# A change to a kernel

A Trainium2 kernel in raw Bass. Each change is traced through the code before it is run; then its result is given, and at the end why.

## The inputs

From the reference program:

~~~python
D_MODEL = 2048
BATCH = 1
SEQ = 256
DEPTH = 1
GRID_W = 64
CTX_LEN = 256
EPS = 1e-6
N_BRANCH = 3
N_MOD = 6
N_HEADS = 16
N_KV_HEADS = 4
HEAD_DIM = 128
GROUP = N_HEADS // N_KV_HEADS
ROPE_PAIRS = HEAD_DIM // 4
ROPE_THETA = 10000.0
Q_BLOCK = 128
Q_WIDTH = N_HEADS * HEAD_DIM
KV_WIDTH = N_KV_HEADS * HEAD_DIM
LRU_WIDTH = D_MODEL
LRU_BLOCKS = 16
LRU_BLOCK = LRU_WIDTH // LRU_BLOCKS
LRU_CONV = 4
LRU_C = 8.0
SC_WIDTH = D_MODEL
SC_CONV = 3
PEER_HEADS = 8
PEER_NKEYS = 128
PEER_EXPERTS = PEER_NKEYS * PEER_NKEYS
PEER_QDIM = 256
PEER_TOPK = 16
PEER_BLOCK = 64
IN_SPLITS = (Q_WIDTH, KV_WIDTH, KV_WIDTH, LRU_WIDTH, LRU_WIDTH, SC_WIDTH, SC_WIDTH, SC_WIDTH, N_BRANCH * D_MODEL)
IN_WIDTH = Q_WIDTH + 2 * KV_WIDTH + 2 * LRU_WIDTH + 3 * SC_WIDTH + N_BRANCH * D_MODEL
kernel_name = 'hybrid_dit_gqa_rglru_shortconv_peer'
~~~

The reference program's inputs, by name, type and shape:

~~~text
x: float32 [1, 256, 2048]
c: float32 [1, 2048]
ctx: float32 [1, 256, 2048]
c_ctx: float32 [2048]
w_mod: float32 [1, 2048, 12288]
b_mod: float32 [1, 12288]
norm_mix: float32 [1, 2048]
norm_ffn: float32 [1, 2048]
w_in: float32 [1, 2048, 19456]
q_norm: float32 [1, 128]
k_norm: float32 [1, 128]
lru_conv_w: float32 [1, 4, 2048]
lru_conv_b: float32 [1, 2048]
lru_wa: float32 [1, 2, 16, 128, 128]
lru_ba: float32 [1, 2, 2048]
lru_wx: float32 [1, 2, 16, 128, 128]
lru_bx: float32 [1, 2, 2048]
lru_lambda: float32 [1, 2, 2048]
sc_conv_w: float32 [1, 3, 2048]
sc_conv_b: float32 [1, 2048]
w_o_attn: float32 [1, 2048, 2048]
w_o_lru: float32 [1, 2048, 2048]
w_o_sc: float32 [1, 2048, 2048]
w_out: float32 [1, 2048, 2048]
peer_wq: float32 [1, 2048, 2048]
peer_k1: float32 [1, 8, 128, 128]
peer_k2: float32 [1, 8, 128, 128]
peer_u: float32 [1, 16384, 2048]
peer_v: float32 [1, 16384, 2048]
~~~

## The kernel

This version passes the check below. Parts that the changes do not touch are left out, as marked.

~~~python
import numpy as np
import concourse.bass as bass
from concourse import mybir
from contextlib import ExitStack
F32 = mybir.dt.float32
F32R = mybir.dt.float32r
U32 = mybir.dt.uint32
ALU = mybir.AluOpType
ACT = mybir.ActivationFunctionType
AX = mybir.AxisListType
P = 128
D = 2048
KT = D // P
T = 256
CW = 256
WIDE = 512
NW = D // WIDE
HK = KT // 2
NCH = D // CW
HEADS, KVH, HD = 16, 4, 128
GRID_W = 64
ROPE_PAIRS = HD // 4
EPS = 1e-6
LRU_TAPS, SC_TAPS = 4, 3
PH, NKEYS, TOPK = 8, 128, 16
EXPERTS = NKEYS * NKEYS
RING = 4
PIECE = HK // 2
SPLITS = 4
# ... lines 30 to 34 left out
MOD_H = 2 * 2 * NCH
LRU0 = MOD_H
# ... lines 37 to 62 left out
class Steps:
    def __init__(self, sem, names, primed=False):
        self.sem, self.names, self.ahead, self.next = sem, list(names), len(names) if primed else 0, 0
        assert len(set(self.names)) == len(self.names)
    def inc(self, name):
        assert self.names[self.next % len(self.names)] == name, (name, self.names[self.next % len(self.names)])
        self.next += 1
        return self.sem, 1
    def at(self, i, name):
        return self.sem, i * len(self.names) + (self.ahead + self.names.index(name) + 1)
ARENA = 212800
def build(nc, a_stream, a_params, a_consts, a_x, a_ctx, a_gates, a_gains, a_crow, a_wmod, a_bmod, a_gffn, a_keys, a_u, a_v, out):
    ctx = ExitStack()
    with ctx:
# ... lines 77 to 79 left out
        def sem(name):
            return ctx.enter_context(nc.semaphore(name))
        OFF = -(-nc.sbuf_base // 32) * 32
        ctx.enter_context(nc.sbuf_tensor("arena", [P, ARENA // 4 + 8], F32))
        def sb(name, offset, shape, dt=F32):
            size = int(np.prod(shape[1:])) * 4
            assert offset % 32 == 0 and offset + size <= ARENA, (name, offset, size)
            return nc.alloc_sbuf_tensor_at(name, shape, dt, offset=OFF + offset)
        HB = HK * CW * 4
        W = [sb(f"w{s}", s * HB, [P, HK, CW]) for s in range(RING)]
        R_SPLIT = RING * HB
        PB = PIECE * CW * 4
        wh = [sb(f"wh{i}", R_SPLIT + i * PB, [P, PIECE, CW], F32R) for i in range(SPLITS)]
        wl = [sb(f"wl{i}", R_SPLIT + (SPLITS + i) * PB, [P, PIECE, CW], F32R) for i in range(SPLITS)]
# ... lines 94 to 97 left out
        hc, hx = [[both[:, w, i, :, :] for i in (0, 1)] for w in (0, 1)]
        R_BR = 131072
        br = pair("br", R_BR)
        R_Y = 163840
        y = sb("y", R_Y, [P, 2, D])
# ... lines 103 to 106 left out
        R_D = R_C + 1312 + CCW * 4
        ones = sb("ones", R_D, [P, P])
        sT = sb("sT", R_D + 512, [P, KT, 2])
        mcol = sb("mcol", R_D + 640, [P, 2 * KT, 2])
        cof = sb("cof", R_D + 896, [P, 2, 2 * KT])
        tiny = sb("tiny", R_D + 1152, [P, 2])
        def pc(name, i=0, n=1):
            return par[:, PCOLS[name][0] + i:PCOLS[name][0] + i + n]
        ident = con[:, 0:P]
        cosq = con[:, P:P + T].rearrange("p (t d) -> p t d", t=2)
        sinq = con[:, P + T:P + 2 * T].rearrange("p (t d) -> p t d", t=2)
# ... lines 118 to 129 stand in the diff
        ub = sb("ub", o, [P, 2, 2 * T]); o += 4096
        tt_ = sb("tt", o, [P, 2, 2 * T]); o += 4096
        aa = sb("aa", o, [P, 2, 2 * T]); o += 4096
        sq = sb("sq", o, [P, 2, 2 * T]); o += 4096
        iu = sb("iu", o, [P, 2, 2 * T]); o += 4096
        hf = sb("hf", o, [P, 2 * T]); o += 2048
        hb = sb("hb", o, [P, 2 * T]); o += 2048
# ... lines 137 to 167 left out
        bias_ = sb("bias", o, [P, 4]); o += 32
# ... lines 169 to 182 left out
        NU, NV = 4, 8
        U = [sb(f"u{i}", R_HX + 16384 + 8192 * i, [P, D]) for i in range(NU)]
        V = [sb(f"v{i}", at, [P, D]) for i, at in enumerate(
# ... lines 186 to 219 left out
        ps = ctx.enter_context(nc.psum_tensor("ps", [P, 8, 2 * T], F32))
        arrived = [sem(f"arrived{s}") for s in range(RING)]
        piece_used = sem("piece_used")
        hi_done, lo_done = sem("hi_done"), sem("lo_done")
        apart_count = [sem("apart_dve"), sem("apart_pool")]
        par_in, xs_in = sem("par_in"), sem("xs_in")
        wg_in, x2_in, m_in = sem("wg_in"), sem("x2_in"), sem("m_in")
        mr_in = [sem(f"mr_in{i}") for i in range(NM)]
        products_done, m2_in = sem("products_done"), sem("m2_in")
        crow_in, brow_in, m_stored = sem("crow_in"), sem("brow_in"), sem("m_stored")
        rows_in = sem("rows_in")
# ... lines 231 to 247 stand in the diff
                   [f"{w}{b}" for w in ("r0_", "i0_", "r1_", "i1_", "t0_", "t1_", "e0_", "e1_", "sq")] + ([] if b else ["gs"])], primed=True)
        VT = Steps(sem("dve_taps"), [f"tap{b}{k}" for b in (0, 1) for k in range(4)], primed=True)
        VL = Steps(sem("dve_lru"), [w for b in (0, 1) for w in [f"{w}{b}" for w in ("iu", "rc", "n1", "n2")] + ([] if b else ["gp", "gx"])
                   + [f"{w}{b}" for w in ("a", "dq", "dr", "sf", "sc", "sx", "hs")] + ([] if b else ["gl"])
                   + [f"{w}{b}" for w in ("ly", "bh", "bl")]], primed=True)
        VZ = Steps(sem("dve_pad"), ["lru", "sc"])
        AO = [Steps(sem(f"act_out{b}"), ["sg"], primed=True) for b in range(3)]
        VO = [Steps(sem(f"dve_out{b}"), ["z"] + ["ya"] * (b > 0), primed=True) for b in range(3)]
# ... lines 256 to 258 left out
        AC = Steps(sem("act_silu"), ["sig"])
# ... lines 260 to 264 left out
        VK = Steps(sem("dve_keys"), ["ck", "sk0", "sk1", "cq", "sq0", "sq1", "ss", "rc", "n0", "g0", "n1", "g1"]
                   + [f"{w}{i}" for i in (2, 3) for w in ("n", "c", "s0", "s1", "a")])
        q_squared, q_rooted, q_turned, q_stored = (sem(f"q_{w}") for w in ("squared", "rooted", "turned", "stored"))
        VN = Steps(sem("dve_rope"), ["c0", "c1", "ss", "s00", "s01", "s10", "s11", "a0", "a1", "rc", "sc"])
        scored, p_turned, heads_done = sem("scored"), sem("p_turned"), sem("heads_done")
        exps_done, p_stored = sem("exps_done"), sem("p_stored")
        VQ = Steps(sem("dve_peaks"), ["mx", "nm"])
        VP = Steps(sem("dve_norms"), ["rs", "pn"])
        VH_ = Steps(sem("dve_heads"), ["hi", "lo"])
        AS = Steps(sem("act_sc"), ["cg0", "cg1"], primed=True)
        VS = Steps(sem("dve_sc"), [w for i in (0, 1) for w in [f"cu{i}"] + [f"k{k}{b}_{i}" for k in range(SC_TAPS) for b in (0, 1)] + [f"{w}{i}" for w in ("bg", "bh", "bl")]], primed=True)
        VW = Steps(sem("dve_wout"), [f"{w}{c}{t}" for c in (0, 1) for t in (0, 1) for w in ("m", "a")], primed=True)
        VF = Steps(sem("dve_ffn"), ["g1", "rc0"] + [f"{w}{t}{half}" for half in (0, 1) for t in (0, 1) for w in ("hm", "ha")] + ["acc0"])
        AF = Steps(sem("act_ffn"), ["ss0", "ss1", "rt"] + [f"hT{k}" for k in range(KT)])
        PF = Steps(sem("pe_ffn"), [f"hT{k}" for k in range(KT)])
        PR = Steps(sem("pe_route"), ["s0", "s1"])
# ... lines 281 to 283 left out
        VR = Steps(sem("dve_route"), [w + f"_{t}" for t in (0, 1) for w in top + ["cand", "ma2", "ia2", "mr2", "mb2", "ib2",
                   "fi", "nm", "hi", "lo", "fp", "o1", "p1", "e1", "o2", "p2", "e2", "idx", "rg", "gt"]])
        AG = Steps(sem("act_gelu"), ["sg0", "sg1"])
        AE = Steps(sem("act_experts"), [f"dg{t}{k}" for t in (0, 1) for k in range(TOPK)], primed=True)
        VE = Steps(sem("dve_experts"), [w for t in (0, 1) for w in [f"d{t}{k}" for k in range(TOPK)]
                   + [f"{w}{t}" for w in ("g1", "g2", "g3", "g4", "w")]], primed=True)
# ... lines 290 to 296 stand in the diff
        def apart(engine):
            engine.sem_inc(apart_count[engine is nc.gpsimd], 1)
        @block.sync
        def _(sp):
            for s in range(RING):
                sp.dma_start(W[s][:, :, :], a_stream[s].rearrange("p (k n) -> p k n", n=CW)).then_inc(arrived[s], 16)
            def load(i, s):
                sp.dma_start(W[s][:, :, :], a_stream[bass.ds(i * RING + s, 1), :, :].rearrange("o p (k n) -> (o p) k n", n=CW))\
                    .then_inc(arrived[s], 16)
            def by_pe(i0, i1):
                with sp.Fori(i0, i1) as i:
# ... lines 308 to 314 stand in the diff
                    load(i, s)
            by_pe(WQ0 // RING + 1, HALVES // RING)
            for t in (0, 1):
                sp.wait_ge(*VX.at(0, f"o{t}"))
                sp.dma_start(out[t], acc[:, t, :]).then_inc(stored, 16)
            sp.wait_ge(stored, 32)
        @block.tensor
        def _(pe):
            for st_ in PRIMED_P:
                pe.sem_inc(st_.sem, st_.ahead)
            mm = nc.tensor.matmul
            def pieces(first, turn, per, p0, n):
                for p in range(p0, p0 + n):
                    pe.wait_ge(lo_done, turn * per + 2 * (first - LRU0) + p + 1)
                    yield (p - p0) * PIECE, wh[p % SPLITS], wl[p % SPLITS]
            def proj(first, turn, p0, outs, moving, per=8, part=range(4)):
                for p in part:
                    (k0, hi, lo), = pieces(first, turn, per, p0 + p, 1)
                    for kk in range(PIECE):
                        k = p * PIECE + kk
                        started = set()
                        for blk in (0, 1):
                            cols = slice(blk * P, (blk + 1) * P)
                            for w, parts in ((hi, (0, 1)), (lo, (0,))):
                                for i, src in enumerate(moving):
                                    bank, c0 = outs(blk, i)
                                    for part_ in parts:
                                        last = mm(ps[:, bank, c0:c0 + T], w[:, kk, cols], src[part_][:, k, :],
                                                  start=(k == 0 and bank not in started), stop=(k == KT - 1), skip_group_check=True)
                                        started.add(bank)
                    last.then_inc(piece_used, 1)
            def proj_both(first, turn, p0, banks, per=8, part=range(4)):
                for p in part:
                    (k0, hi, lo), = pieces(first, turn, per, p0 + p, 1)
                    for kk in range(PIECE):
                        k = p * PIECE + kk
                        for blk in (0, 1):
                            cols = slice(blk * P, (blk + 1) * P)
                            for n, (w, part_) in enumerate(((hi, 0), (hi, 1), (lo, 0))):
                                last = mm(ps[:, banks + blk, :].rearrange("p (s t) -> p s t", s=2), w[:, kk, cols], both[:, :, part_, k, :],
                                          start=(k == 0 and n == 0), stop=(k == KT - 1 and n == 2), skip_group_check=True)
                    last.then_inc(piece_used, 1)
            def tokens(first, turn, per, p0, outs, still):
                for p in range(4):
                    (k0, hi, lo), = pieces(first, turn, per, p0 + p, 1)
                    for kk in range(PIECE):
                        k = p * PIECE + kk
                        for t, (src, tile) in enumerate(still):
                            out_, first_in_bank = outs(t)
                            cols = slice(tile * P, (tile + 1) * P)
                            mm(out_, src[0][:, k, cols], hi[:, kk, :], start=(k == 0 and first_in_bank), stop=False, skip_group_check=True)
                            mm(out_, src[0][:, k, cols], lo[:, kk, :], start=False, stop=False, skip_group_check=True)
                            last = mm(out_, src[1][:, k, cols], hi[:, kk, :], start=False, stop=(k == KT - 1), skip_group_check=True)
                    last.then_inc(piece_used, 1)
            def wide(first, turn, per, p0, bank, src, part=range(8), still=None):
                for p in part:
                    (k0, hi, lo), = pieces(first, turn, per, p0 + p, 1)
                    hi, lo = (x[:, :, :].rearrange("p (k a) n -> p k (a n)", a=2) for x in (hi, lo))
                    for kk in (0, 1):
                        k = 2 * p + kk
                        for i, (of, t) in enumerate(still or ((src, 0), (src, 1))):
                            rows = slice(t * P, (t + 1) * P)
                            mm(ps[:, bank + i, :], of[0][:, k, rows], hi[:, kk, :], start=(k == 0), stop=False)
# ... lines 378 to 413 stand in the diff
                    pe.wait_ge(*(AL.at(j, "e1_0") if b else AL.at(j - 1, "e1_1")))
                    pe.wait_ge(*(VL.at(j, "iu0") if b else VL.at(j - 1, "iu1")))
                    for d in (0, 1):
                        for w in (0, 1):
                            mm(ps[:, 3 + 2 * w + d, :], wg[:, b, 2 * d + w, :], ub[:, b, :], start=True, stop=True)\
                                .then_inc(*PL.inc(f"g{b}{d}{'ri'[w]}"))
                pe.wait_ge(*VL.at(j - 1, "gl"))
                proj(LRU0, j, 4, lambda blk, i: (2, blk * T), (hx,))
                pe.wait_ge(wg_in, j * 16 + 16)
                gate_products(0)
                if more:
                    pe.wait_ge(*AD.at(j, "pad1"))
                    proj_both(LRU0, j, 8, 0)
                gate_products(1)
            with pe.Fori(0, NCH - 1) as j:
                lru_turn(j, True)
            lru_turn(NCH - 1, False)
            def out_turn(n, h0, j, between=None, gated=False):
                if not gated:
                    pe.wait_ge(*AO[n].at(j - 1, "sg"))
                    wide(h0, j, 16, 0, 0, hx)
                if between is not None:
                    between(j)
                if n == 0:
                    pe.wait_ge(*VL.at(NCH - 1, "bl1"))
                elif n == 1:
                    pe.wait_ge(*VH_.at(HEADS - 1, "lo"))
                else:
                    pe.wait_ge(*VS.at(NCH // 2 - 1, "bl1"))
                pe.wait_ge(*VO[n].at(j - 1, "z"))
# ... lines 444 to 447 left out
            def turned_y(j):
# ... lines 449 to 451 left out
                for kk in range(4):
                    for t in (0, 1):
                        last = nc.tensor.transpose(ps[:, 4 + kk // 2, (kk % 2 * 2 + t) * P:(kk % 2 * 2 + t + 1) * P],
# ... lines 455 to 461 left out
            def turned_keys(i):
                pe.wait_ge(*VK.at(0, f"{'ggaa'[i]}{i}"))
                for h in range(KVH):
                    last = nc.tensor.transpose(ps[:, i, h * P:(h + 1) * P], kA[:, i, h * HD:(h + 1) * HD], ident)
# ... lines 466 to 476 left out
            def turned_queries(g, t):
                pe.wait_ge(*VN.at(g, f"a{t}"))
                for h in range(4):
                    last = nc.tensor.transpose(ps[:, 2 * (g % 2) + t, h * P:(h + 1) * P], qA[:, t, h * HD:(h + 1) * HD], ident)
# ... lines 481 to 488 left out
            def turned_weights(n):
# ... lines 490 to 492 left out
                for kt in range(4):
                    last = nc.tensor.transpose(ps[:, 6, kt * P:(kt + 1) * P], pr[:, n % 3, kt * P:(kt + 1) * P], ident)
                last.then_inc(p_turned, 1)
            def values(hd):
# ... lines 497 to 499 left out
                for kt in range(4):
                    last = mm(ps[:, 7, 0:T], vT[:, kt, hd // 4 * HD:(hd // 4 + 1) * HD], pT[:, hd % 2, kt, :], start=(kt == 0), stop=(kt == 3))
# ... lines 502 to 560 left out
            for k in range(KT):
# ... lines 562 to 565 left out
                for t in (0, 1):
                    last = nc.tensor.transpose(ps[:, 4 + k % 4, t * P:(t + 1) * P], hN[:, t, k * P:(k + 1) * P], ident)
                last.then_inc(*PF.inc(f"hT{k}"))
            pe.wait_ge(*AF.at(0, f"hT{KT - 1}"))
            def route(turn, slot0):
                for q in (0, 1):
                    s = slot0 + q
                    pe.wait_ge(arrived[s], turn * 16 + 16 * (WQ0 // RING + 1))
                    for kk in range(HK):
                        k = q * HK + kk
                        for blk in (0, 1):
                            last = mm(ps[:, 4, blk * T:(blk + 1) * T], W[s][:, kk, blk * P:(blk + 1) * P], hT[:, k, :],
                                      start=(k == 0 and blk == 0), stop=(k == KT - 1), skip_group_check=True)
                    last.then_inc(piece_used, 2)
            def scores(h, first=False):
# ... lines 581 to 584 left out
                for t in (0, 1):
                    for s in (0, 1):
                        last = mm(ps[:, 5 + t, s * NKEYS:(s + 1) * NKEYS], qT[:, s, t * P:(t + 1) * P], keys[:, s, :],
                                  start=(s == 0), stop=True, skip_group_check=True)
                    last.then_inc(*PR.inc(f"s{t}"))
            def experts(h, *tiles):
                for t in tiles:
                    for k in range(TOPK):
# ... lines 593 to 595 left out
                        if k == 0:
                            pe.wait_ge(*(VA.at(h, "ac0") if t else VA.at(h - 1, "ac1")))
                        for b in range(4):
                            last = mm(ps[:, b, :], dg[:, k % 4, :], V[n % NV][:, b * 512:(b + 1) * 512],
                                      start=(k == 0), stop=(k == TOPK - 1))
                        last.then_inc(*PE_.inc(f"v{t}{k}"))
# ... lines 602 to 605 left out
            with pe.Fori(0, PH // 2 - 1) as i:
# ... lines 607 to 610 left out
                    experts(i * 2 + odd, 1)
            experts(PH - 2, 0, 1)
            experts(PH - 1, 0, 1)
        @block.scalar
        def _(act):
            for st_ in PRIMED_A:
                act.sem_inc(st_.sem, st_.ahead)
# ... lines 618 to 648 stand in the diff
            split(LRU0, 0, 0, 5)
            split(LRU0, 0, 0, 6)
            def pads(j, used):
                act.wait_ge(piece_used, used)
                for b in (0, 1):
                    act.wait_ge(*VT.at(j - 1, f"tap{b}3"))
                    fn(pad[:, b, :, LRU_TAPS // 2:LRU_TAPS // 2 + T], ps[:, b, :].rearrange("p (s t) -> p s t", s=2), ACT.Copy)\
                        .then_inc(*AD.inc(f"pad{b}"))
            pads(0, 2 * LRU0 + 4)
            split(LRU0, 0, 0, 7)
            def lru_turn(j, more):
                def gate_work(b):
                    for d in (0, 1):
                        for w, name in enumerate(("ba", "bx")):
                            act.wait_ge(*PL.at(j, f"g{b}{d}{'ri'[w]}"))
                            fn(ps[:, 3 + 2 * w + d, :], ps[:, 3 + 2 * w + d, :], ACT.Sigmoid,
                               bias=par[:, bass.ds(j * 2 + (PCOLS[name][0] + d * KT + b), 1)]).then_inc(*AL.inc(f"{'ri'[w]}{d}_{b}"))
                    act.wait_ge(*(VL.at(j, "sx0") if b else VL.at(j - 1, "sx1")))
                    act.wait_ge(*AL.at(j, f"i1_{b}"))
                    for d in (0, 1):
                        fn(tt_[:, d, :], ps[:, 3 + d, :], ACT.Tanh, scale=cof[:, 0, bass.ds(j * 2 + (d * KT + b), 1)])\
# ... lines 670 to 674 left out
                    fn(sq[:, :, :], tt_[:, :, :], ACT.Sqrt, scale=4.0, bias=tiny[:, 0:1]).then_inc(*AL.inc(f"sq{b}"))
                for p in (8, 9, 10):
                    split(LRU0, j, 8, p)
                act.wait_ge(piece_used, j * 8 + (2 * LRU0 + 8))
                act.wait_ge(*VL.at(j - 1, "gl"))
                fn(gp[:, :], ps[:, 2, :], ACT.Square).then_inc(*AL.inc("gq"))
                split(LRU0, j, 8, 11)
                gate_work(0)
                act.wait_ge(*VL.at(j, "gx"))
# ... lines 684 to 768 left out
            for n in range(UNITS + 3):
                if n < UNITS:
# ... lines 771 to 775 left out
                    fn(pr[:, n % 3, :], ps[:, 4 + n % 2, :], ACT.Exp, scale=qri[:, g % 2, 4 * qt + hh:4 * qt + hh + 1],
                       bias=bias_[:, n % 4:n % 4 + 1], accum_out=psum_[:, n % 4:n % 4 + 1]).then_inc(exps_done, 1)
# ... lines 778 to 856 left out
            def diagonals(h, t, routed=None):
                act.wait_ge(*VE.at(h, f"w{t}"))
                for k in range(TOPK):
                    n = t * TOPK + k
                    act.wait_ge(*(PE_.at(h, "v%d%d" % divmod(n - 4, TOPK)) if n >= 4 else PE_.at(h - 1, f"v1{TOPK - 4 + k}")))
                    fn(dg[:, k % 4, :], ident, ACT.Copy, scale=wt[:, t, k:k + 1]).then_inc(*AE.inc(f"dg{t}{k}"))
                    if k == 11 and routed is not None:
                        gates(routed, t)
            def turn(h, more=True, queries_too=True):
# ... lines 866 to 869 left out
                if not more:
                    act.wait_ge(*VE.at(h, "g31"))
# ... lines 872 to 881 left out
            with act.Fori(0, PH - 2) as h:
# ... lines 883 to 886 left out
        def _(dve):
            for st_ in PRIMED_V:
                dve.sem_inc(st_.sem, st_.ahead)
            tt, tsc, stt = nc.vector.tensor_tensor, nc.vector.tensor_scalar, nc.vector.scalar_tensor_tensor
            nc.vector.memset(ones[:, :], 1.0).then_inc(*V0_.inc("ones"))
            nc.vector.memset(tiny[:, 0:1], TINY).then_inc(*V0_.inc("tiny"))
# ... lines 893 to 909 stand in the diff
            tt(lm[1][:, :], lm[0][:, :], lam, ALU.max).then_inc(*V0_.inc("abs"))
            dve.wait_ge(*A0.at(0, "ez"))
            tsc(lm[3][:, :], lm[2][:, :], 2.0, None, ALU.add).then_inc(*V0_.inc("z2"))
            dve.wait_ge(*V0_.at(0, "z2"))
            nc.vector.reciprocal(lm[3][:, :], lm[3][:, :]).then_inc(*V0_.inc("rz"))
            dve.wait_ge(*V0_.at(0, "rz"))
            tt(lm[2][:, :], lm[2][:, :], lm[3][:, :], ALU.mult).then_inc(*V0_.inc("s"))
            dve.wait_ge(*V0_.at(0, "s"))
            tt(lm[3][:, :], lm[2][:, :], lm[2][:, :], ALU.mult).then_inc(*V0_.inc("s2"))
            dve.wait_ge(*V0_.at(0, "s2"))
            tsc(lm[4][:, :], lm[3][:, :], 1.0 / 17, None, ALU.mult).then_inc(*V0_.inc("q0"))
            for i in range(1, 8):
                dve.wait_ge(*V0_.at(0, f"q{i - 1}"))
                stt(lm[4][:, :], lm[4][:, :], 1.0 / (17 - 2 * i), lm[3][:, :], ALU.add, ALU.mult).then_inc(*V0_.inc(f"q{i}"))
            dve.wait_ge(*V0_.at(0, "q7"))
            stt(lm[4][:, :], lm[4][:, :], 1.0, lm[2][:, :], ALU.add, ALU.mult).then_inc(*V0_.inc("s1"))
            tsc(lm[5][:, :], lm[0][:, :], 0.0, None, ALU.max).then_inc(*V0_.inc("mx"))
            dve.wait_ge(*V0_.at(0, "mx"))
            stt(lm[5][:, :], lm[4][:, :], 2.0, lm[5][:, :], ALU.mult, ALU.add).then_inc(*V0_.inc("sp"))
# ... lines 929 to 965 stand in the diff
                dve.wait_ge(*PL.at(j - 1, f"g{b}1i"))
                dve.wait_ge(*VL.at(j - 1, f"iu{b}"))
                uv = ub[:, b, :].rearrange("p (s t) -> p s t", s=2)
                for k in range(LRU_TAPS):
                    wk = par[:, bass.ds(j * 2 + (PCOLS["lru_w"][0] + k * KT + b), 1)]
                    if k == 0:
                        tsc(uv, pad[:, b, :, 0:T], wk, par[:, bass.ds(j * 2 + (PCOLS["lru_b"][0] + b), 1)],
                            ALU.mult, ALU.add).then_inc(*VT.inc(f"tap{b}0"))
                    else:
                        dve.wait_ge(*VT.at(j, f"tap{b}{k - 1}"))
                        stt(uv, pad[:, b, :, k:k + T], wk, uv, ALU.mult, ALU.add).then_inc(*VT.inc(f"tap{b}{k}"))
            def driven(j, b):
                dve.wait_ge(*AL.at(j, f"i1_{b}"))
                tt(iu[:, :, :], ps[:, 5:7, :], ub[:, b:b + 1, :].to_broadcast([P, 2, 2 * T]), ALU.mult).then_inc(*VL.inc(f"iu{b}"))
            def decays(j, b):
                dve.wait_ge(*AL.at(j, f"e1_{b}"))
                tsc(aa[:, :, :], aa[:, :, :], 1.0, 0.5, ALU.add, ALU.mult).then_inc(*VL.inc(f"rc{b}"))
                dve.wait_ge(*AL.at(j, f"sq{b}"))
                dve.wait_ge(*VL.at(j, f"rc{b}"))
                stt(tt_[:, :, :], tt_[:, :, :], 1.0, aa[:, :, :], ALU.add, ALU.mult).then_inc(*VL.inc(f"n1{b}"))
                dve.wait_ge(*VL.at(j, f"n1{b}"))
                stt(aa[:, :, :], tt_[:, :, :], 2.0, aa[:, :, :], ALU.subtract, ALU.mult).then_inc(*VL.inc(f"n2{b}"))
            def gelu_inner(j):
                dve.wait_ge(*AL.at(j, "gq"))
                tsc(gp[:, :], gp[:, :], GELU_A, 1.0, ALU.mult, ALU.add).then_inc(*VL.inc("gp"))
                dve.wait_ge(*VL.at(j, "gp"))
                tt(gp[:, :], gp[:, :], ps[:, 2, :], ALU.mult).then_inc(*VL.inc("gx"))
            def drives(j, b):
                dve.wait_ge(*VL.at(j, f"n2{b}"))
                tsc(tt_[:, :, :], aa[:, :, :], -2.0, -1.0, ALU.mult, ALU.add).then_inc(*VL.inc(f"a{b}"))
                tt(sq[:, :, :], sq[:, :, :], aa[:, :, :], ALU.mult).then_inc(*VL.inc(f"dq{b}"))
                dve.wait_ge(*VL.at(j, f"dq{b}"))
                tt(iu[:, :, :], iu[:, :, :], sq[:, :, :], ALU.mult).then_inc(*VL.inc(f"dr{b}"))
# ... lines 999 to 1063 left out
            def y_low(j):
                for b in (0, 1):
                    dve.wait_ge(*AY.at(j, f"h{b}"))
                    rows = slice(4 * j + 2 * b, 4 * j + 2 * b + 2)
# ... lines 1068 to 1212 left out
            for i in range(NCH // 2):
                for w in (0, 1):
# ... lines 1215 to 1240 left out
                    rows = lambda x: x[:, bass.ds(i * 4 + 2 * w, 2), :].rearrange("p b t -> p (b t)")
# ... lines 1242 to 1289 left out
            def route(h, t, odd, used=True):
# ... lines 1291 to 1306 left out
                for s in (0, 1):
                    part = slice(s * NKEYS, (s + 1) * NKEYS)
# ... lines 1309 to 1371 left out
            def add(h, t):
# ... lines 1373 to 1399 left out
        def _(pool):
# ... lines 1401 to 1436 left out
            with pool.Fori(0, PH // 2 - 1) as i:
# ... lines 1438 to 1440 left out
def kernel(**inputs):
# ... lines 1442 to 1444 left out
    def cols(v):
        v = v.reshape(-1, KT, P)
        return v.transpose(2, 0, 1).reshape(P, -1)
    def halves(w):
        n = w.shape[1] // CW
        return w.reshape(2, HK, P, n, CW).transpose(3, 0, 2, 1, 4).reshape(2 * n, P, HK * CW)
    def wides(w):
        n = w.shape[1] // WIDE
        return w.reshape(4, 4, P, n, WIDE).transpose(3, 0, 2, 1, 4).reshape(n, 4, P, HK * CW)
    w_mod, w_in = halves(a["w_mod"][0]), halves(a["w_in"][0])
    q, k, v, lx, lg, bg, cg, u, g0, g1, g2 = (int(x) // CW * 2 for x in np.cumsum(
        [0, D, KVH * HD, KVH * HD] + [D] * 7))
    take = lambda at, n=NCH: w_in[at:at + 2 * n].reshape(n, 2, P, HK * CW)
# ... lines 1458 to 1464 stand in the diff
    assert len(stream) == HALVES
    cc = np.stack([cols(a["c"])[:, :], cols(a["c_ctx"])], axis=2).reshape(P, 2 * KT)
    params = np.concatenate([
        cc, cols(a["b_mod"][0, :2 * D]), cols(a["norm_mix"]),
        cols(a["lru_conv_w"][0]), cols(a["lru_conv_b"]), cols(a["lru_ba"][0]), cols(a["lru_bx"][0]), cols(a["lru_lambda"][0]),
        cols(a["sc_conv_w"][0]), cols(a["sc_conv_b"])], axis=1)
    gates = np.stack([a["lru_wa"][0], a["lru_wx"][0]], axis=1)
    gates = gates.reshape(2, 2, NCH, 2, P, P).transpose(2, 4, 3, 0, 1, 5).reshape(NCH, P, -1)
    keys = np.stack([a["peer_k1"][0], a["peer_k2"][0]], axis=1).transpose(0, 3, 1, 2).reshape(PH, P, 2 * NKEYS)
    inv = (10000.0 ** (-np.arange(ROPE_PAIRS, dtype=np.float32) / ROPE_PAIRS)).astype(np.float32)
    pos = np.arange(T)
    row, col = (pos // GRID_W).astype(np.float32), (pos % GRID_W).astype(np.float32)
    angle = np.concatenate([row[:, None] * inv, row[:, None] * inv, col[:, None] * inv, col[:, None] * inv], axis=1)
    sign = np.tile(np.repeat([-1.0, 1.0], ROPE_PAIRS), 2)
    by_tile = lambda x: x.reshape(2, P, HD).transpose(1, 0, 2).reshape(P, T)
    consts = np.concatenate([np.eye(P), by_tile(np.cos(angle.astype(np.float64))), by_tile(np.sin(angle.astype(np.float64)) * sign),
                             np.tile(np.arange(TOPK), (P, 1))], axis=1).astype(np.float32)
    arrays = {
        "stream": stream, "params": params, "consts": consts, "x": a["x"][0], "ctx": a["ctx"][0], "gates": gates, "gains": np.stack([a["q_norm"].reshape(HD), a["k_norm"].reshape(HD)]),
        "crow": a["c"],
        "wmod": a["w_mod"][0, :, 2 * D:].T.reshape(MT, P, D), "bmod": a["b_mod"][0, 2 * D:].reshape(MT, P), "gffn": a["norm_ffn"], "keys": keys,
# ... lines 1486 to 1496 left out
~~~

## The check

Each version is built for the chip and then run in the instruction-level simulator with its race detector on. The run must end, and the outputs must be finite and agree with the reference within bounds. A version can fail by a data race, a semaphore race, a deadlock, NaN or inf, wrong values, a read of memory that it has not written, or a refusal by the build. The simulator fills memory that was never written with NaN and refuses most reads of bytes that still belong to an earlier tile.

## Change 1, to the kernel above

~~~diff
--- before.py
+++ after.py
@@ -118,12 +118,14 @@
         iota = con[:, P + 2 * T:CCW]
         xs = sb("xs", R_BR, [P, 4, D])
         xT = sb("xT", R_Y, [P, KT, 4 * P])
-        junk = sb("junk", R_SPLIT, [P, D])
-        ssq = sb("ssq", R_SPLIT + 8192, [P, 4])
-        rin0 = sb("rin0", R_SPLIT + 8224, [P, 4])
-        sig0 = sb("sig0", R_SPLIT + 8256, [P, 2 * KT])
-        mrow = sb("mrow", R_SPLIT + 16384, [P, 2 * D])
-        lm = [sb(f"lm{i}", R_SPLIT + 8448 + 128 * i, [P, 2 * KT]) for i in range(6)]
+        junk = sb("junk", R_Y, [P, D])
+        R_S = R_Y + KT * 4 * P * 4
+        ssq = sb("ssq", R_S, [P, 4])
+        rin0 = sb("rin0", R_S + 32, [P, 4])
+        sig0 = sb("sig0", R_S + 64, [P, 2 * KT])
+        sS = sb("sS", R_S + 192, [P, KT, 4], F32R)
+        lm = [sb(f"lm{i}", R_S + 448 + 128 * i, [P, 2 * KT]) for i in range(6)]
+        mrow = sb("mrow", R_S + 1216, [P, 2, 2 * CW])
         o = R_Y
         wg = sb("wg", o, [P, 2, 4, P]); o += 4096
         pad = sb("pad", o, [P, 2, 2, T + LRU_TAPS - 1]); o += 4160
@@ -231,17 +233,20 @@
         keys_in, x2_stored, last_in, stored = sem("keys_in"), sem("x2_stored"), sem("last_in"), sem("stored")
         u_in = [sem(f"u_in{i}") for i in range(NU)]
         v_in = [sem(f"v_in{i}") for i in range(NV)]
-        A0 = Steps(sem("act_start"), ["sig", "ez"] + [f"ss{i}" for i in range(4)] + ["rt"])
-        V0_ = Steps(sem("dve_start"), ["ones", "tiny", "eps", "st", "neg", "abs", "z2", "rz", "s", "s2", "q0"]
-                    + [f"q{i}" for i in range(1, 8)] + ["s1", "mx", "sp", "c4", "c8", "rin"] + [f"xn{i}" for i in range(4)]
-                    + [f"xT{k}" for k in range(KT)])
-        PM = Steps(sem("pe_mod"), ["rows"])
-        AH = Steps(sem("act_h"), [f"{w}{k}" for k in range(KT) for w in ("c", "x")])
+        A0 = Steps(sem("act_start"), ["sig", "ez"] + [f"ss{i}" for i in range(4)] + ["rt", "xn0", "xn1"])
+        V0_ = Steps(sem("dve_start"), ["ones", "tiny", "eps", "st", "sh", "sl", "neg", "abs", "z2", "rz", "s", "s2", "q0"]
+                    + [f"q{i}" for i in range(1, 8)] + ["s1", "mx", "sp", "c4", "c8", "rin"] + ["xn2", "xn3"])
         P0 = Steps(sem("pe_start"), [f"xT{k}" for k in range(KT)])
-        VM = Steps(sem("dve_mod"), ["m0", "m1"], primed=True)
-        LAG = 2
-        VH = Steps(sem("dve_h"), ["col", "b", "sc"] + [w for k in range(KT + LAG) for w in
-                   [f"{w}{k}" for w in "cx" if k < KT] + [f"lo_{w}{k - LAG}" for w in "cx" if k >= LAG]])
+        MODS, MP = MOD_H // 4, 4
+        FREED = (3, 4, 7, 8)
+        mod_hi, mod_lo = sem("mod_hi"), sem("mod_lo")
+        xt_copied = [sem("xt_dve"), sem("xt_act")]
+        rows_copied, rows_turned = sem("rows_copied"), sem("rows_turned")
+        VM = Steps(sem("dve_mod"), ["b0", "b1", "s0", "s1"])
+        AH = Steps(sem("act_h"), ["vc", "hc", "hx"])
+        VV = Steps(sem("dve_v"), ["x"])
+        VH = Steps(sem("dve_h"), [f"lo_{w}" for w in "cx"])
+        SIDES = (("c", hc, 0, 1), ("x", hx, T, 0))
         PL = Steps(sem("pe_lru"), [f"g{b}{d}{w}" for b in (0, 1) for d in (0, 1) for w in "ri"], primed=True)
         AD = Steps(sem("act_pad"), ["pad0", "pad1"], primed=True)
         AL = Steps(sem("act_lru"), ["gq"] + [w for b in (0, 1) for w in
@@ -290,7 +295,7 @@
         VA = Steps(sem("dve_adds"), ["ac0", "ac1"], primed=True)
         PE_ = Steps(sem("pe_experts"), [f"v{t}{k}" for t in (0, 1) for k in range(TOPK)], primed=True)
         VX = Steps(sem("dve_last"), ["m0", "o0", "m1", "o1"])
-        PRIMED_V = [VM, VT, VL] + VO + [VS, VW, VE, VA]
+        PRIMED_V = [VT, VL] + VO + [VS, VW, VE, VA]
         PRIMED_A = [AD, AL] + AO + [AS, AE]
         PRIMED_P = [PL, PE_]
         block = ctx.enter_context(nc.Block())
@@ -308,7 +313,13 @@
                     for s in range(RING):
                         sp.wait_ge(piece_used, i * (2 * RING) + 2 * (s - RING + 1))
                         load(i, s)
-            by_pe(1, LRU0 // RING + 1)
+            for i in range(1, LRU0 // RING + 1):
+                for s in (2, 0, 3, 1):
+                    if s < 2:
+                        sp.wait_ge(mod_lo, MP * (i - 1) + 2 * (s + 1))
+                    else:
+                        sp.wait_ge(piece_used, 8 * (i - 1) + 4 * s - 6)
+                    sp.dma_start(W[s][:, :, :], a_stream[i * RING + s].rearrange("p (k n) -> p k n", n=CW)).then_inc(arrived[s], 16)
             with sp.Fori(LRU0 // RING + 1, WQ0 // RING + 1) as i:
                 for s in range(RING):
                     sp.wait_ge(lo_done, i * (2 * RING) + 2 * (s - RING + 1 - LRU0))
@@ -378,36 +389,65 @@
                             mm(ps[:, bank + i, :], of[0][:, k, rows], lo[:, kk, :], start=False, stop=False)
                             last = mm(ps[:, bank + i, :], of[1][:, k, rows], hi[:, kk, :], start=False, stop=(k == KT - 1))
                     last.then_inc(piece_used, 1)
-            def mod_turns(i0, i1):
-                with pe.Fori(i0, i1) as i:
-                    for c in (0, 1):
-                        pe.wait_ge(*VM.at(i - 1, f"m{c}"))
-                        for q in (0, 1):
-                            s = 2 * c + q
-                            pe.wait_ge(arrived[s], i * 16 + 16)
-                            for kk in range(HK):
-                                k = q * HK + kk
-                                last = mm(ps[0:2, c, 0:CW], sT[:, k, :], W[s][:, kk, :], start=(k == 0), stop=(k == KT - 1))
-                            last.then_inc(piece_used, 2)
-            pe.wait_ge(*V0_.at(0, "st"))
-            mod_turns(0, MOD_H // 8)
+            def mod_turn(c):
+                b = 2 * (c % 2)
+                if c >= 2:
+                    pe.wait_ge(rows_copied, 2 * (c - 1))
+                for h_ in (0, 1):
+                    pe.wait_ge(arrived[2 + h_], 16 * (c + 1))
+                    for kk in range(HK):
+                        last = mm(ps[0:2, b + 1, 0:CW], sT[:, h_ * HK + kk, :], W[2 + h_][:, kk, :], start=(h_ == 0 and kk == 0),
+                                  stop=(h_ == 1 and kk == HK - 1), skip_group_check=True)
+                    last.then_inc(piece_used, 2)
+                    for p in (2 * h_, 2 * h_ + 1):
+                        m = MP * c + p
+                        pe.wait_ge(mod_lo, m + 1)
+                        for kk in range(PIECE):
+                            k = p * PIECE + kk
+                            mm(ps[0:4, b, 0:CW], sS[:, k, 0:4], wh[m % SPLITS][:, kk, :], start=(k == 0), stop=False, skip_group_check=True)
+                            last = mm(ps[0:2, b, 0:CW], sS[:, k, 0:2], wl[m % SPLITS][:, kk, :], start=False,
+                                      stop=(k == KT - 1), skip_group_check=True)
+                        last.then_inc(piece_used, 1)
+                    if h_ == 0 and c >= 4:
+                        rows_turn(c - 1)
+            def rows_turn(c):
+                pe.wait_ge(rows_copied, 2 * (c + 1))
+                if c:
+                    pe.wait_ge(*VM.at(c - 1, "s0"))
+                for i in range(2):
+                    nc.tensor.transpose(ps[:, 4, 4 * i:4 * i + 4], mrow[0:4, c % 2, i * P:(i + 1) * P], ident[0:4, 0:4])
+                for i in range(2):
+                    last = nc.tensor.transpose(ps[:, 4, 8 + 2 * i:10 + 2 * i], mrow[0:2, c % 2, CW + i * P:CW + (i + 1) * P], ident[0:2, 0:2])
+                last.then_inc(rows_turned, 1)
+            def first_piece(p):
+                pe.wait_ge(*VH.at((p + 1) * PIECE - 1, "lo_x"))
+                proj_both(LRU0, 0, 0, 0, part=(p,))
+            pe.wait_ge(*V0_.at(0, "sl"))
+            for c in range(2):
+                mod_turn(c)
             pe.wait_ge(par_in, 32)
+            rows_turn(0)
+            mod_turn(2)
+            rows_turn(1)
+            mod_turn(3)
             for k in range(KT):
                 if k == 0:
+                    pe.wait_ge(*VM.at(1, "s0"))
+                    pe.wait_ge(*A0.at(0, "xn1"))
                     pe.wait_ge(*V0_.at(0, "xn3"))
                 if k >= 4:
-                    pe.wait_ge(*V0_.at(0, f"xT{k - 4}"))
+                    pe.wait_ge(xt_copied[k % 2], (k - 4) // 2 + 1)
                 for t in range(4):
                     last = nc.tensor.transpose(ps[:, 4 + k % 4, t * P:(t + 1) * P], xs[:, t, k * P:(k + 1) * P], ident)
                 last.then_inc(*P0.inc(f"xT{k}"))
-            mod_turns(MOD_H // 8, MOD_H // 4)
-            pe.wait_ge(*VM.at(MOD_H // 4 - 1, "m1"))
-            for i in range(2 * KT):
-                last = nc.tensor.transpose(ps[:, 2, 2 * i:2 * i + 2], mrow[0:2, i * P:(i + 1) * P], ident[0:2, 0:2])
-            last.then_inc(*PM.inc("rows"))
-            for p in range(4):
-                pe.wait_ge(*VH.at(0, f"lo_x{(p + 1) * PIECE - 1}"))
-                proj_both(LRU0, 0, 0, 0, part=(p,))
+            pe.wait_ge(xt_copied[0], KT // 2)
+            rows_turn(2)
+            for c in range(4, MODS):
+                mod_turn(c)
+            first_piece(0)
+            rows_turn(MODS - 1)
+            for p in range(1, 4):
+                first_piece(p)
             def lru_turn(j, more):
                 def gate_products(b):
                     pe.wait_ge(*VT.at(j, f"tap{b}3"))
@@ -618,31 +658,67 @@
             fn = nc.scalar.activation
             act.dma_start(par[:, :], a_params).then_inc(par_in, 16)
             act.dma_start(con[:, :], a_consts).then_inc(par_in, 16)
+            act.wait_ge(par_in, 32)
+            fn(sig0[:, :], pc("c", 0, 2 * KT), ACT.Sigmoid).then_inc(*A0.inc("sig"))
+            def mod_split(m):
+                c, p = divmod(m, MP)
+                act.wait_ge(arrived[p // 2], 16 * (c + 1))
+                if c:
+                    act.wait_ge(piece_used, 8 * (c - 1) + FREED[p])
+                fn(wh[m % SPLITS][:, :, :], W[p // 2][:, p % 2 * PIECE:(p % 2 + 1) * PIECE, :], ACT.Copy).then_inc(mod_hi, 1)
+            def tiles(c):
+                act.wait_ge(*VM.at(c, "s1"))
+                for k in (2 * c, 2 * c + 1):
+                    for w, to, at, v in SIDES:
+                        x, scale, bias = xT[:, k, at:at + T], mcol[:, KT + k, v:v + 1], mcol[:, k, v:v + 1]
+                        if w == "c":
+                            fn(x, x, ACT.Identity, scale=scale, bias=bias).then_inc(*AH.inc("vc"))
+                            act.wait_ge(*AH.at(k, "vc"))
+                        else:
+                            act.wait_ge(*VV.at(k, "x"))
+                        fn(to[0][:, k, :], x, ACT.Copy).then_inc(*AH.inc("h" + w))
+            act.wait_ge(*V0_.at(0, "abs"))
+            fn(lm[2][:, :], lm[1][:, :], ACT.Exp, scale=-1.0).then_inc(*A0.inc("ez"))
+            for m in range(4):
+                mod_split(m)
             act.dma_start(xs[:, 0:2, :], a_ctx.rearrange("(t p) d -> p t d", p=P)).then_inc(xs_in, 16)
             act.dma_start(xs[:, 2:4, :], a_x.rearrange("(t p) d -> p t d", p=P)).then_inc(xs_in, 16)
-            act.wait_ge(par_in, 32)
-            fn(sig0[:, :], pc("c", 0, 2 * KT), ACT.Sigmoid).then_inc(*A0.inc("sig"))
-            act.wait_ge(*V0_.at(0, "abs"))
-            fn(lm[2][:, :], lm[1][:, :], ACT.Exp, scale=-1.0).then_inc(*A0.inc("ez"))
+            for m in range(4, 8):
+                mod_split(m)
             act.wait_ge(xs_in, 32)
             for i in range(4):
                 if i:
                     act.wait_ge(*A0.at(0, f"ss{i - 1}"))
                 fn(junk[:, :], xs[:, i, :], ACT.Square, accum_out=ssq[:, i:i + 1]).then_inc(*A0.inc(f"ss{i}"))
+                mod_split(8 + i)
             act.wait_ge(*A0.at(0, "ss3"))
             act.wait_ge(*V0_.at(0, "eps"))
             fn(rin0[:, :], ssq[:, :], ACT.Sqrt, scale=1.0 / D, bias=tiny[:, 1:2]).then_inc(*A0.inc("rt"))
+            mod_split(12)
+            act.wait_ge(*V0_.at(0, "rin"))
+            for i in (0, 1):
+                fn(xs[:, i, :], xs[:, i, :], ACT.Copy, scale=rin0[:, i:i + 1]).then_inc(*A0.inc(f"xn{i}"))
+                mod_split(13 + i)
+            mod_split(15)
+            for k in range(1, KT, 2):
+                act.wait_ge(*P0.at(0, f"xT{k}"))
+                fn(xT[:, k, :], ps[:, 4 + k % 4, :], ACT.Copy).then_inc(xt_copied[1], 1)
             def split(first, turn, per, p, slots=None):
                 s, q = (p // 2) % RING, p % 2
                 act.wait_ge(arrived[s], turn * (per * 2) + 16 * ((first + p // 2) // RING + 1))
                 act.wait_ge(piece_used, turn * per + (2 * first + p - SPLITS + 1))
                 fn(wh[p % SPLITS][:, :, :], W[s][:, q * PIECE:(q + 1) * PIECE, :], ACT.Copy).then_inc(hi_done, 1)
-            for k in range(KT):
-                for w, to, at in (("c", hc, 0), ("x", hx, T)):
-                    act.wait_ge(*VH.at(0, f"{w}{k}"))
-                    if k % PIECE == 0 and w == "c":
-                        split(LRU0, 0, 0, k // PIECE)
-                    fn(to[0][:, k, :], xT[:, k, at:at + T], ACT.Copy).then_inc(*AH.inc(f"{w}{k}"))
+            for c in range(4, MODS):
+                for p in range(4):
+                    mod_split(MP * c + p)
+                for i in {4: (0, 1), 5: (2, 3), 6: (4, 5)}.get(c, ()):
+                    tiles(i)
+            tiles(MODS - 2)
+            split(LRU0, 0, 0, 0)
+            split(LRU0, 0, 0, 1)
+            split(LRU0, 0, 0, 2)
+            tiles(MODS - 1)
+            split(LRU0, 0, 0, 3)
             act.wait_ge(*VZ.at(0, "lru"))
             act.dma_start(wg[:, :, :, :], a_gates[0].rearrange("p (b g n) -> p b g n", b=2, g=4)).then_inc(wg_in, 16)
             split(LRU0, 0, 0, AHEAD - 1)
@@ -893,17 +969,48 @@
             nc.vector.memset(tiny[:, 1:2], EPS).then_inc(*V0_.inc("eps"))
             dve.wait_ge(*A0.at(0, "sig"))
             tt(sT[:, :, :].rearrange("p k v -> p (k v)"), sig0[:, :], pc("c", 0, 2 * KT), ALU.mult).then_inc(*V0_.inc("st"))
+            dve.wait_ge(*V0_.at(0, "st"))
             def low(first, turn, per, p):
                 s, q = (p // 2) % RING, p % 2
                 dve.wait_ge(hi_done, turn * per + (2 * (first - LRU0) + p + 1))
                 tt(wl[p % SPLITS][:, :, :], W[s][:, q * PIECE:(q + 1) * PIECE, :], wh[p % SPLITS][:, :, :].bitcast(F32), ALU.subtract)\
                     .then_inc(lo_done, 1)
-            def mod_rows(i0, i1):
-                with dve.Fori(i0, i1) as i:
-                    for c in (0, 1):
-                        dve.wait_ge(piece_used, i * 8 + (4 * c + 4))
-                        nc.vector.tensor_copy(mrow[0:2, bass.ds(i * (2 * CW) + c * CW, CW)], ps[0:2, c, 0:CW]).then_inc(*VM.inc(f"m{c}"))
-            mod_rows(0, MOD_H // 8 - 1)
+            def mod_low(m):
+                c, p = divmod(m, MP)
+                dve.wait_ge(mod_hi, m + 1)
+                tt(wl[m % SPLITS][:, :, :], W[p // 2][:, p % 2 * PIECE:(p % 2 + 1) * PIECE, :], wh[m % SPLITS][:, :, :].bitcast(F32), ALU.subtract)\
+                    .then_inc(mod_lo, 1)
+            def mod_rows(c):
+                if c >= 2:
+                    dve.wait_ge(rows_turned, c - 1)
+                dve.wait_ge(piece_used, 8 * c + 8)
+                nc.vector.tensor_copy(mrow[0:4, c % 2, 0:CW], ps[0:4, 2 * (c % 2), 0:CW]).then_inc(rows_copied, 1)
+                nc.vector.tensor_copy(mrow[0:2, c % 2, CW:2 * CW], ps[0:2, 2 * (c % 2) + 1, 0:CW]).then_inc(rows_copied, 1)
+            def mod_cols(c):
+                dve.wait_ge(rows_turned, c + 1)
+                got = ps[:, 4, 0:8].rearrange("p (b v) -> p b v", v=4)
+                shift, scale = mcol[:, 2 * c:2 * c + 2, :], mcol[:, KT + 2 * c:KT + 2 * c + 2, :]
+                wide_ = lambda x: x.unsqueeze(2).to_broadcast([P, 2, 2])
+                tt(shift, got[:, :, 0:2], wide_(pc("b_mod", 2 * c, 2)), ALU.add).then_inc(*VM.inc("b0"))
+                stt(scale, ps[:, 4, 8:12].rearrange("p (b v) -> p b v", v=2), 1.0, wide_(pc("b_mod", KT + 2 * c, 2)), ALU.add, ALU.add).then_inc(*VM.inc("b1"))
+                dve.wait_ge(*VM.at(c, "b1"))
+                tt(shift, shift, got[:, :, 2:4], ALU.add).then_inc(*VM.inc("s0"))
+                tt(scale, scale, wide_(pc("norm_mix", 2 * c, 2)), ALU.mult).then_inc(*VM.inc("s1"))
+            def values_x(c):
+                dve.wait_ge(*VM.at(c, "s1"))
+                for k in (2 * c, 2 * c + 1):
+                    x = xT[:, k, T:2 * T]
+                    tsc(x, x, mcol[:, KT + k, 0:1], mcol[:, k, 0:1], ALU.mult, ALU.add).then_inc(*VV.inc("x"))
+            def tile_lows(c):
+                for k in (2 * c, 2 * c + 1):
+                    for w, to, at, v in SIDES:
+                        dve.wait_ge(*AH.at(k, "h" + w))
+                        tt(to[1][:, k, :], xT[:, k, at:at + T], to[0][:, k, :].bitcast(F32), ALU.subtract).then_inc(*VH.inc("lo_" + w))
+            nc.vector.tensor_copy(sS[:, :, 0:2], sT[:, :, :]).then_inc(*V0_.inc("sh"))
+            dve.wait_ge(*V0_.at(0, "sh"))
+            tt(sS[:, :, 2:4], sT[:, :, :], sS[:, :, 0:2].bitcast(F32), ALU.subtract).then_inc(*V0_.inc("sl"))
+            for m in range(MP):
+                mod_low(m)
             lam = pc("lam", 0, 2 * KT)
             tsc(lm[0][:, :], lam, -1.0, None, ALU.mult).then_inc(*V0_.inc("neg"))
             dve.wait_ge(*V0_.at(0, "neg"))
@@ -929,37 +1036,48 @@
             dve.wait_ge(*V0_.at(0, "sp"))
             tsc(cof[:, 0, :], lm[5][:, :], 4.0, None, ALU.mult).then_inc(*V0_.inc("c4"))
             tsc(cof[:, 1, :], lm[5][:, :], -8.0, None, ALU.mult).then_inc(*V0_.inc("c8"))
+            mod_rows(0)
+            for m in range(MP, 3 * MP):
+                mod_low(m)
+            mod_cols(0)
+            mod_rows(1)
             dve.wait_ge(*A0.at(0, "rt"))
             nc.vector.reciprocal(rin0[:, :], rin0[:, :]).then_inc(*V0_.inc("rin"))
             dve.wait_ge(*V0_.at(0, "rin"))
-            for i in range(4):
+            mod_low(3 * MP)
+            for i in (2, 3):
                 tsc(xs[:, i, :], xs[:, i, :], rin0[:, i:i + 1], None, ALU.mult).then_inc(*V0_.inc(f"xn{i}"))
-            mod_rows(MOD_H // 8 - 1, MOD_H // 8)
-            for k in range(KT):
+                mod_low(3 * MP + i - 1)
+            mod_low(3 * MP + 3)
+            mod_cols(1)
+            mod_rows(2)
+            mod_rows(3)
+            for k in range(0, KT, 2):
                 dve.wait_ge(*P0.at(0, f"xT{k}"))
-                nc.vector.tensor_copy(xT[:, k, :], ps[:, 4 + k % 4, :]).then_inc(*V0_.inc(f"xT{k}"))
-            mod_rows(MOD_H // 8, MOD_H // 4)
-            dve.wait_ge(*PM.at(0, "rows"))
-            nc.vector.tensor_copy(mcol[:, :, :], ps[:, 2, 0:4 * KT].rearrange("p (b v) -> p b v", v=2)).then_inc(*VH.inc("col"))
-            dve.wait_ge(*VH.at(0, "col"))
-            tt(mcol[:, :, :], mcol[:, :, :], pc("b_mod", 0, 2 * KT).unsqueeze(2).to_broadcast([P, 2 * KT, 2]), ALU.add).then_inc(*VH.inc("b"))
-            dve.wait_ge(*VH.at(0, "b"))
-            stt(mcol[:, KT:2 * KT, :], mcol[:, KT:2 * KT, :], 1.0, pc("norm_mix", 0, KT).unsqueeze(2).to_broadcast([P, KT, 2]),
-                ALU.add, ALU.mult).then_inc(*VH.inc("sc"))
-            dve.wait_ge(*VH.at(0, "sc"))
-            for k in range(KT + LAG):
-                if k < KT:
-                    tsc(xT[:, k, 0:T], xT[:, k, 0:T], mcol[:, KT + k, 1:2], mcol[:, k, 1:2], ALU.mult, ALU.add).then_inc(*VH.inc(f"c{k}"))
-                    tsc(xT[:, k, T:2 * T], xT[:, k, T:2 * T], mcol[:, KT + k, 0:1], mcol[:, k, 0:1], ALU.mult, ALU.add)\
-                        .then_inc(*VH.inc(f"x{k}"))
-                if k >= LAG:
-                    i = k - LAG
-                    for w, to, at in (("c", hc, 0), ("x", hx, T)):
-                        dve.wait_ge(*AH.at(0, f"{w}{i}"))
-                        tt(to[1][:, i, :], xT[:, i, at:at + T], to[0][:, i, :].bitcast(F32), ALU.subtract).then_inc(*VH.inc(f"lo_{w}{i}"))
-                if k < KT and k % PIECE == PIECE - 1:
-                    low(LRU0, 0, 0, k // PIECE)
-            dve.wait_ge(*VH.at(0, f"lo_x{KT - 1}"))
+                nc.vector.tensor_copy(xT[:, k, :], ps[:, 4 + k % 4, :]).then_inc(xt_copied[0], 1)
+            dve.wait_ge(xt_copied[1], KT // 2)
+            dve.wait_ge(xt_copied[0], KT // 2)
+            for c in range(4, MODS):
+                for p in range(4):
+                    mod_low(MP * c + p)
+                if c == 4:
+                    mod_cols(2)
+                mod_cols(c - 1)
+                for i in {4: (0, 1), 5: (2, 3), 6: (4, 5)}.get(c, ()):
+                    values_x(i)
+                for i in {5: (0, 1), 6: (2, 3), 7: (4, 5)}.get(c, ()):
+                    tile_lows(i)
+                mod_rows(c)
+            values_x(MODS - 2)
+            low(LRU0, 0, 0, 0)
+            tile_lows(MODS - 2)
+            mod_cols(MODS - 1)
+            values_x(MODS - 1)
+            low(LRU0, 0, 0, 1)
+            low(LRU0, 0, 0, 2)
+            tile_lows(MODS - 1)
+            low(LRU0, 0, 0, 3)
+            dve.wait_ge(*VH.at(KT - 1, "lo_x"))
             nc.vector.memset(pad[:, :, :, :], 0.0).then_inc(*VZ.inc("lru"))
             def taps(j, b):
                 dve.wait_ge(*AD.at(j, f"pad{b}"))
@@ -1458,7 +1576,7 @@
     out_of = lambda gate, w: np.concatenate([wides(a["w_in"][0][:, gate * CW // 2:gate * CW // 2 + D]), wides(w[0])], axis=1).reshape(-1, P, HK * CW)
     mix = lambda *parts: np.stack(parts, axis=1).reshape(-1, P, HK * CW)
     stream = np.concatenate([
-        w_mod[:MOD_H], mix(take(lx), take(lg)), out_of(g1, a["w_o_lru"]),
+        mix(w_mod[:MOD_H // 2].reshape(NCH, 2, P, HK * CW), w_mod[MOD_H // 2:MOD_H].reshape(NCH, 2, P, HK * CW)), mix(take(lx), take(lg)), out_of(g1, a["w_o_lru"]),
         *[wides(a["w_in"][0][:, i * CW // 2:i * CW // 2 + n]).reshape(-1, P, HK * CW) for i, n in ((k, KVH * HD), (v, KVH * HD), (q, D))], out_of(g0, a["w_o_attn"]),
         mix(take(cg), take(u), take(bg)), out_of(g2, a["w_o_sc"]),
         wides(a["w_out"][0]).reshape(-1, P, HK * CW), halves(a["peer_wq"][0])])
~~~

### Trace

1. The hunks, in order.
- Buffers: `junk` moves to R_Y; `ssq`, `rin0`, `sig0`, `lm` and the new `sS` (F32R) sit at R_S = R_Y + 32768; `mrow` becomes [P, 2, 512] at R_S + 1216.
- Semaphores: `mod_hi`, `mod_lo`, `xt_copied`, `rows_copied`, `rows_turned` and `VV` are new. `A0`, `V0_`, `VM`, `AH` and `VH` get new name lists. `PM` goes, and `VM` leaves PRIMED_V.
- Sync: eight unrolled reload turns with slot order 2, 0, 3, 1.
- PE: `mod_turn` (banks 0 to 3), `rows_turn` (bank 4), `first_piece`.
- ACT: `mod_split`, `tiles`, odd `xT` copies, `xn0`/`xn1`, and a new order of the start work.
- DVE: `mod_low`, `mod_rows`, `mod_cols`, `values_x`, `tile_lows`.
- Host: the stream's modulation part is mixed as shift halves, then scale halves.

2. Space. R_S = 163840 + 32768 = 196608. `mrow` starts at 197824, takes 2·512·4 = 4096 bytes and ends at 201920, under ARENA = 212800. `sS` takes 16·4·4 = 256 bytes from R_S + 192 to R_S + 448, where `lm` starts; six `lm` buffers of 128 bytes end at R_S + 1216. No overlap among these. The value of R_C is in left-out lines, so the distance to it cannot be formed.

3. Stream order. `w_mod[:16]` holds the shift columns as 8 chunks of 2 halves, `w_mod[16:32]` the scale columns. Stacking on axis 1 gives, per turn c, slots 0 and 1 = shift, slots 2 and 3 = scale. `mod_turn` multiplies `W[2 + h_]` into bank b+1 and the split pieces of slots 0 and 1 into bank b. `mod_cols` sends bank b's columns to `mcol[2c]` and the others to `mcol[KT + 2c]`. This agrees.

4. `piece_used` in a turn: raw half +2 (2), pieces 0 and 1 (3, 4), raw half +2 (6), pieces 2 and 3 (7, 8). FREED = (3, 4, 7, 8) agrees. Eight turns give 64 = 2·LRU0. For the LRU split, p = 0 waits for 61 where wh[0] was freed at 59; p = 2 waits for 63 and p = 3 for 64, the exact releases. Closed.

5. Sync reloads, i = 1: slot 2 waits `piece_used` ≥ 2, slot 0 `mod_lo` ≥ 2, slot 3 `piece_used` ≥ 6, slot 1 `mod_lo` ≥ 4. At i = 8 the values are 58, 30, 62, 32. `arrived[s]` ends at 144, which `split(LRU0, 0, 0, p)` expects: 16·((32 + 0)//4 + 1) = 144. Slot 0 is read by ACT's split and DVE's subtraction; `mod_lo` follows both. Closed.

6. Bank 0 and its bits. For turn 0 the first matmul `ps[0:4, b, 0:CW]` has start at k = 0, and the `ps[0:2, ...]` one with `wl` does not. The Trainium skill's PSUM page says bits behave per quadrant and column, so rows 0 and 1 accumulate onto the first product, and rows 2 and 3 keep s_lo·w_hi. `mod_cols` adds `got[:, :, 2:4]`. The values agree. Rows 2 and 3 never see stop=True, but `skip_group_check=True` is set, and that page says `last_mm` has no observable effect.

7. Start of ACT, run by hand. After the two DMAs: `act.wait_ge(par_in, 32)`, then Sigmoid with `A0.inc("sig")`. The two `def`s issue nothing. Next comes `act.wait_ge(*V0_.at(0, "abs"))`, then `ez`, and only then `for m in range(4): mod_split(m)`. The first increment of `mod_hi` is inside `mod_split(0)`.
The list is ones, tiny, eps, st, sh, sl, neg, abs, so `V0_.at(0, "abs")` asks for 8. `V0_` is not in PRIMED_V.

8. Start of DVE, run by hand. ones (1), tiny (2), eps (3), wait for `sig`, st (4), wait st, then the `def`s, sh (5), wait sh, sl (6). Next is `for m in range(MP): mod_low(m)`, whose first instruction is `dve.wait_ge(mod_hi, m + 1)` with m = 0, so `mod_hi` ≥ 1. After the loop come `lam`, the `neg` instruction (7) and `abs` (8).

9. Question: can either side advance? DVE needs `mod_hi` ≥ 1, incremented only by ACT's `mod_split`, which stands behind the wait for `V0_` ≥ 8. `V0_` stands at 6, and the two missing increments stand on DVE's queue behind `mod_low(0)`. Could another engine supply them? `mod_hi` has one `.then_inc(mod_hi, 1)` in the printed code, in ACT's helper; `V0_.inc` appears only on DVE. Could the queue pass the wait? Neither `neg` nor `abs` is issued before the engine's own wait in program order; the PSUM page describes VectorE and ScalarE queues as strict FIFO. The lines between are context lines of one hunk, so no left-out line can place `abs` earlier. The cycle is closed: ACT waits for `abs`, DVE waits for `mod_hi`.

10. Who else stops. PE passes `V0_.at(0, "sl")` = 6 and `arrived[2]` = 16, does eight raw matmuls into bank 1, adds 2 to `piece_used`, then waits `mod_lo` ≥ 1. Sync reloads slot 2 and waits for `mod_lo` ≥ 2. Both hang behind the same cycle.

11. Is something met earlier? Up to that point: `sh` reads `sT` after the st wait, and `sl` reads `sS[:, :, 0:2]` after the sh wait. PE reads `sT` after sl. The reload of W[2] follows `piece_used` ≥ 2, attached to the last matmul reading it. Bank 1 has no reader yet. No race shows. For the build: name order in `A0` is sig, ez, ss0 to ss3, rt, xn0, xn1, as issued, and `V0_` likewise. The new float32r matmuls have 4 or 2 stationary columns; the Trainium skill does not say these are refused.

12. Remaining places, briefly. `rows_turn(c)` waits `rows_copied` ≥ 2(c+1) and `VM.at(c - 1, "s0")`, the last read of bank 4 (`s1` reads only `mcol` and the `norm_mix` columns). The `xT` transposes wait `VM.at(1, "s0")` before writing bank 4. For c = 4, DVE's `mod_cols(2)` precedes `mod_cols(3)`, whose `rows_turn(3)` needs it. `mod_rows(c)` reuses `mrow[c % 2]` after `rows_turned` ≥ c−1, and `mod_turn(c)` its banks after `rows_copied` ≥ 2(c−1). These close.

13. Weighing. The ACT/DVE cycle of step 9 is independent of timing and is met in the first instructions of the kernel. The unseen R_C boundary and the narrow float32r operands are only small alternatives. The forecast is that the run stops with ACT waiting on `abs` and DVE on `mod_hi`.

Verdict before the run: it deadlocks (chance of passing: 2 in 100).

### Result

The version deadlocked.

~~~text
DeadlockException: Deadlock detected!
simulate(): machine quiescent with 57 timeline(s) still parked — deadlock:
  core 0 I-12096: parked on SemWait { wait: SyncWait { sync_type: semaphore, id: 190, ant_name: Some("dve_heads"), wait_mode: sem_ge_imm, wait_value: Some(32), wait_reg: None }, receive_overhead_ns: 8 }
  core 0 I-192: parked on SemWait { wait: SyncWait { sync_type: semaphore, id: 143, ant_name: Some("mod_lo"), wait_mode: sem_ge_imm, wait_value: Some(2), wait_reg: None }, receive_overhead_ns: 0 }
  core 0 I-369: parked on SemWait { wait: SyncWait { sync_type: semaphore, id: 143, ant_name: Some("mod_lo"), wait_mode: sem_ge_imm, wait_value: Some(1), wait_reg: None }, receive_overhead_ns: 29 }
~~~

## Trying a fix

Step 9 found this cycle. The message shows its dependents from step 10: I-369 wants `mod_lo` 1, and I-192 wants `mod_lo` 2. Issuing `mod_split(0)` to `mod_split(3)` before ACT's wait for `abs` supplies `mod_hi` while keeping DVE's early subtractions.

~~~diff
--- before.py
+++ after.py
@@ -678,8 +678,8 @@
                             act.wait_ge(*VV.at(k, "x"))
                         fn(to[0][:, k, :], x, ACT.Copy).then_inc(*AH.inc("h" + w))
+            for m in range(4):
+                mod_split(m)
             act.wait_ge(*V0_.at(0, "abs"))
             fn(lm[2][:, :], lm[1][:, :], ACT.Exp, scale=-1.0).then_inc(*A0.inc("ez"))
-            for m in range(4):
-                mod_split(m)
             act.dma_start(xs[:, 0:2, :], a_ctx.rearrange("(t p) d -> p t d", p=P)).then_inc(xs_in, 16)
             act.dma_start(xs[:, 2:4, :], a_x.rearrange("(t p) d -> p t d", p=P)).then_inc(xs_in, 16)
~~~

The first four splits wait only for `arrived[0]` and `arrived[1]` at 16, so DVE passes its subtractions and reaches `abs`; ACT then issues `ez`. The name order of `A0` and every count and address stay unchanged. The later handshakes through turn 7 also close when counted by hand. The remaining risk is a fault the early stop hid: the narrow float32r matmuls, or an overlap or wait resting on left-out lines. Chance of passing: 84 in 100.

The patched version passed the check.

The pass confirms that issuing the first four splits before ACT's wait for `abs` lets the start-up run through; the patched version was not run on a chip. The patch cures the fault. Every part of the change stays, and `ez` merely stands behind four splits. Issuing DVE's `neg` and `abs` before `for m in range(MP): mod_low(m)` would be another place to mend, which no run tested.

## Why change 1 failed

The deciding rule comes from the code: each engine's own wait blocks the later instructions of its stream. The Trainium skill's hang page names unsatisfiable waits as a cause. Before the change, the waits ahead of `abs` on DVE asked for `sig`, which ACT issued ahead of its wait for `abs`, for PE's `piece_used`, which needed nothing that ACT issued behind that wait, and for DVE's own `neg`. A chip would hang too; not run.

The trace in hindsight. The forecast was right, by the true cause. Step 9 decided it, on the counts of steps 7 and 8, and these hold. Step 10 foretold the two `mod_lo` values that the message prints. Recounted and agreeing: 201920 in step 2, 61 and 59 in step 4, 58, 30, 62, 32 and 144 in step 5. The patched version keeps the `mrow` placement and the float32r matmuls with 4 and 2 stationary columns, so the doubts on the R_C boundary and on a build refusal are settled for the check. The R_C boundary rested on left-out lines. The trace named no second fault.

To carry over. When start-up work is reordered on two engines that signal each other, write both streams side by side, wait by wait, and check that there is no pair of waits, one on each engine, in which each needs an increment that stands behind the other. One of the two increments issued ahead of its engine's wait is enough to open such a pair, as in the patch. Where an increment comes from a third engine, follow that engine's waits as well.
